# A change to a kernel

A Trainium2 kernel in raw Bass. Each change is traced through the code before it is run; then its result is given, and at the end why.

## The inputs

From the reference program:

~~~python
D_MODEL = 1024
BATCH = 1
SEQ = 1024
DEPTH = 1
DEC_BATCH = 8
DEC_SEQ = 4
PAST_LEN = 8192
PAGE_SIZE = 128
CONV_WIDTH = D_MODEL // 2
CONV_GROUPS = 4
CONV_K = 3
DN_HEADS = 4
DN_HEAD_DIM = D_MODEL // 8
DN_WIDTH = DN_HEADS * DN_HEAD_DIM
DN_CONV_K = 4
DN_CHUNK = 64
PEER_HEADS = 8
PEER_NKEYS = 128
PEER_TOPK = 16
PEER_QDIM = 128
PEER_HALF = PEER_QDIM // 2
PEER_EXPERTS = PEER_NKEYS * PEER_NKEYS
PEER_BLOCK = 256
EPS = 1e-6
SPLIT_SIZES = (CONV_WIDTH, CONV_WIDTH, CONV_WIDTH, 3 * DN_WIDTH, DN_WIDTH, DN_HEADS, DN_HEADS, 2 * D_MODEL)
IN_WIDTH = 3 * CONV_WIDTH + 4 * DN_WIDTH + 2 * DN_HEADS + 2 * D_MODEL
kernel_name = "hybrid_conv_deltanet_peer_step"
_drawn_inputs = setup_inputs
def setup_inputs(seed: int = 0) -> dict:
    key = jax.random.key(seed)
    ks = jax.random.split(key, 24)
    f32 = jnp.float32
    nrm = lambda k, shp, s: jax.random.normal(k, shp, f32) * s
    return {
        "x_prompt": nrm(ks[0], (BATCH, SEQ, D_MODEL), 1.0),
        "x_sample": nrm(ks[1], (DEC_BATCH, DEC_SEQ, D_MODEL), 1.0),
        "state_conv_a": nrm(ks[2], (DEPTH, DEC_BATCH, CONV_K - 1, CONV_WIDTH), 1.0),
        "state_conv_qkv": nrm(ks[3], (DEPTH, DEC_BATCH, DN_CONV_K - 1, 3 * DN_WIDTH), 1.0),
        "state_delta": nrm(ks[4], (DEPTH, DEC_BATCH, DN_HEADS, DN_HEAD_DIM, DN_HEAD_DIM), 0.3),
        "g_norm_mix": 1.0 + nrm(ks[5], (DEPTH, D_MODEL), 0.02),
        "w_in": nrm(ks[6], (DEPTH, D_MODEL, IN_WIDTH), D_MODEL ** -0.5),
        "w_conv_a": nrm(ks[7], (DEPTH, CONV_K, CONV_WIDTH), CONV_K ** -0.5),
        "w_conv_qkv": nrm(ks[8], (DEPTH, DN_CONV_K, 3 * DN_WIDTH), DN_CONV_K ** -0.5),
        "a_log": jnp.log(jax.random.uniform(ks[9], (DEPTH, DN_HEADS), f32, 1.0, 16.0)),
        "dt_bias": nrm(ks[10], (DEPTH, DN_HEADS), 0.1),
        "g_dn_norm": 1.0 + nrm(ks[11], (DEPTH, DN_HEAD_DIM), 0.02),
        "w_out_a": nrm(ks[12], (DEPTH, CONV_WIDTH, D_MODEL), CONV_WIDTH ** -0.5),
        "w_out_dn": nrm(ks[13], (DEPTH, DN_WIDTH, D_MODEL), DN_WIDTH ** -0.5),
        "w_o": nrm(ks[14], (DEPTH, D_MODEL, D_MODEL), D_MODEL ** -0.5),
        "g_norm_ffn": 1.0 + nrm(ks[15], (DEPTH, D_MODEL), 0.02),
        "w_query": nrm(ks[16], (DEPTH, D_MODEL, PEER_HEADS * PEER_QDIM), D_MODEL ** -0.5),
        "sub_keys": nrm(ks[17], (DEPTH, 2, PEER_HEADS, PEER_NKEYS, PEER_HALF), PEER_HALF ** -0.5),
        "expert_u": nrm(ks[18], (DEPTH, PEER_EXPERTS, D_MODEL), D_MODEL ** -0.5),
        "expert_v": nrm(ks[19], (DEPTH, PEER_EXPERTS, D_MODEL), 0.5),
        "g_norm_final": 1.0 + nrm(ks[20], (D_MODEL,), 0.02),
    }
def setup_inputs(seed=0):
    import zlib
    import numpy as np
    out = dict(_drawn_inputs(seed))
    spreads = {}
    factors = {'dt_bias': 2.712, 'g_dn_norm': 3.359, 'g_norm_final': 2.947}
    for name, (base, spread) in spreads.items():
        noise = np.random.default_rng([zlib.crc32(name.encode()), seed]).standard_normal(out[name].shape)
        drawn = base * np.exp(spread * noise) if base else spread * noise
        out[name] = __import__('jax').numpy.asarray(drawn.astype(out[name].dtype))
    for name, factor in factors.items():
        out[name] = (out[name] * factor).astype(out[name].dtype)
    return out
~~~

## The kernel

This version passes the check below. Parts that the changes do not touch are left out, as marked.

~~~python
from contextlib import ExitStack
import numpy as np
import concourse.bass as bass
from concourse import mybir
F32 = mybir.dt.float32
F32R = mybir.dt.float32r
BF16 = mybir.dt.bfloat16
F16 = mybir.dt.float16
U32 = mybir.dt.uint32
ALU = mybir.AluOpType
ACT = mybir.ActivationFunctionType
AX = mybir.AxisListType
ds = bass.ds
P = 128
D = 1024
KD = D // P
SEQ = 1024
NSEQ, SLEN = 8, 4
TS = NSEQ * SLEN
T = SEQ + TS
TH = T // 3
NT = SEQ // P
# ... lines 23 to 28 left out
NKEYS = 128
# ... lines 30 to 35 left out
GE = 4
NG = NKEYS // GE
EARLY = 2
LATE = GE - EARLY
NE = NG * EARLY
SEL_E, WM_E = 4, 2
E0 = SEL_E * (SEQ // P + 1)
GSCALE = 2.0 ** 15
WT = 48
WS = 8
# ... lines 46 to 49 left out
def constants():
# ... lines 51 to 54 left out
    def rows(x):
# ... lines 56 to 58 left out
    parts = {"ident": lo == hi, "ones": np.ones((P, P)),
# ... lines 60 to 70 left out
    parts["seqcol"] = np.tile(seq.reshape(1, -1), (P, 1))
    parts["seqrow"] = rows(seq.T)
    parts["sel"] = np.repeat(lo == np.arange(H)[None], P, axis=1)
    at, where = 0, {}
# ... lines 75 to 78 left out
CONSTANTS, CONST_AT = constants()
NCST = CONSTANTS.shape[1]
# ... lines 81 to 87 left out
def program(nc, xT, wall, small, keys, cst, histq, hista, s_in, u_blk, v_blk,
            yT, convq_out, conva_out, sp_out, ss_out, w_dram, q_dram, act_dram):
    with ExitStack() as ctx:
        def sem(name):
            return ctx.enter_context(nc.semaphore(name))
        BASE = -(-nc.sbuf_base // 64) * 64
        arena = ctx.enter_context(nc.sbuf_tensor("arena", [P, (229344 - BASE) // 4 - 8], F32))
        def at(off, name, shape, dt=F32):
            size = int(np.prod(shape[1:])) * (2 if dt in (BF16, F16) else 4)
            assert off % 4 == 0 and BASE + off + size <= 229344, (name, off, size)
            return nc.alloc_sbuf_tensor_at(name, list(shape), dt, offset=BASE + off, align_bytes=4)
        ROW = 4 * T
        XH = at(0, "XH", [P, KD, T], F32R)
        XL = at(8 * ROW, "XL", [P, KD, T], F32R)
        ring = 16 * ROW
        RAW = at(ring, "RAW", [P, 2, D])
        WH = at(ring + 8192, "WH", [P, 2, D], F32R)
        WL = at(ring + 16384, "WL", [P, 2, D], F32R)
        c0 = ring + 24576
        C = at(c0, "C", [P, NCST])
        SW = at(c0 + 4 * NCST, "SW", [P, NSMALL])
        gb_tok = at(c0 + 4 * NCST + 4 * NSMALL, "gb_tok", [P, NT + 1, 8])
        r1 = c0 + 4 * NCST + 4 * NSMALL + 288
# ... lines 111 to 116 stand in the diff
        pad = at(r1, "pad", [P, 2, PADQ])
        cy = at(r1 + 8 * PADQ, "cy", [P, 2, PADQ])
        hist = at(r1 + 16 * PADQ, "hist", [P, NQ, NSEQ, HQ])
        new_q = at(r1 + 16 * PADQ + 4 * NQ * 24, "new_q", [P, NQ, NSEQ + 1, HQ])
        ab = at(r3 + 4 * ROW, "ab", [H, 4, T])
        betaT = at(r4, "betaT", [H, T])
        sq2 = at(r1, "sq2", [P, 2, T])
        rn2 = at(r1 + 2 * ROW, "rn2", [P, 2, T])
        DN1 = at(r1, "DN1", [P, 16, 512])
        DN2 = at(r3 + 4 * ROW, "DN2", [P, 8, 512])
        S = at(r4 + ROW, "S", [P, H, P])
        SS = at(r3 + 4 * ROW, "SS", [P, NSEQ, H, P])
        kbgm = at(r1 + 12 * 2048, "kbgm", [P, H, NSEQ, TS])
        qdm = at(r1 + 14 * 2048, "qdm", [P, H, NSEQ, TS])
        gbt = at(r4 + ROW + 2112, "gbt", [P, 2, 8])
        gsc = at(r4 + ROW + 2048, "gsc", [P, 2, 4])
        ekd = at(r4 + ROW + 2080, "ekd", [P, 2, 4])
        zs = at(r1, "zs", [P, 2, T])
        on = at(r1 + 2 * ROW, "on", [P, 2, T])
# ... lines 136 to 172 left out
        gsum = small_at("gsum", [P, HP])
        iota_b = small_at("iota_b", [P, TOPK], BF16)
        dstart = small_at("dstart", [P, TOPK], BF16)
# ... lines 176 to 189 stand in the diff
        VRAW = at(r2 + 8 * ROW, "VRAW", [P, 4, GE * P])
# ... lines 191 to 197 stand in the diff
            return C[0:rows, a:a + n]
        def thirds(ap):
            return ap.rearrange("p (a b) -> p a b", a=3)
        def pset(s, rows=P):
            return PS[0:rows, 3 * s:3 * s + 3, 0:TH]
        in_c, in_x, in_w = sem("in_c"), sem("in_x"), sem("in_w")
        raw_in = [sem("raw_in0"), sem("raw_in1")]
        hi_done, lo_done, unit_done = sem("hi_done"), sem("lo_done"), sem("unit_done")
# ... lines 206 to 208 left out
        def split_hi(act, n, slot, reads, before):
            act.wait_ge(raw_in[slot], reads)
            if before is not None:
                act.wait_ge(unit_done, before)
            act.activation(WH[:, slot, :], RAW[:, slot, :], ACT.Copy).then_inc(hi_done, 1)
        def split_lo(dve, count, slot):
# ... lines 215 to 232 stand in the diff
            act.wait_ge(r["mm"], KD)
# ... lines 234 to 240 stand in the diff
                    mm = pe.matmul(PS[:, t, 0:TH], const("ones"), sq[:, k % 2, t * TH:t * TH + TH],
                                   start=k == 0, stop=k == KD - 1)
                mm.then_inc(r["mm"], 1)
        xt_done, xh_done, xl_done = sem("xt_done"), sem("xh_done"), sem("xl_done")
        def norm_act(act, base):
            for k in range(KD):
                act.wait_ge(xt_done, base + k + 1)
                act.activation(XH[:, k, :], xt[:, k % 2, :], ACT.Copy).then_inc(xh_done, 1)
        hist_in, hist_a_in, state_in = sem("hist_in"), sem("hist_a_in"), sem("state_in")
        free_q, evac_q, hist_set, conv_q, silu_q, newq_set = (sem(n) for n in (
            "free_q", "evac_q", "hist_set", "conv_q", "silu_q", "newq_set"))
        out_q, out_a, out_s = sem("out_q"), sem("out_a"), sem("out_s")
        out_y = [sem("out_y0"), sem("out_y1")]
        ab_a, ab_v, ab_p, ab_t = sem("ab_a"), sem("ab_v"), sem("ab_p"), sem("ab_t")
        l2_sq, l2_mm, l2_ln, l2_rn, l2_done = (sem(n) for n in ("l2_sq", "l2_mm", "l2_ln", "l2_rn", "l2_done"))
        zeroed = sem("zeroed")
        dn_in, dn_bc, dn_b, dn_dt, dn_eg, dn_d, dn_e, dn_f, dn_g, dn_bt, dn_x, dn_xs, dn_tt, dn_t = (sem(f"dn_{n}") for n in (
            "in", "bc", "b", "dt", "eg", "d", "e", "f", "g", "bt", "x", "xs", "tt", "t"))
        dn_ks, dn_r, dn_v, dn_vs, dn_o, dn_os, dn_ds, dn_st = (sem(f"dn_{n}") for n in (
            "ks", "r", "v", "vs", "o", "os", "ds", "st"))
        dn_m, dn_vm = sem("dn_m"), sem("dn_vm")
        free_c, silu_z, on_done, oh_h, c_hist, bc_done, bh_done, bl_done = (sem(n) for n in (
            "free_c", "silu_z", "on_done", "oh_h", "c_hist", "bc_done", "bh_done", "bl_done"))
        ol_done = sem("ol_done")
        ya_done, newa_set = sem("ya_done"), sem("newa_set")
        sig_done, y_read, m_done, mh_done, ml_done = (sem(n) for n in ("sig_done", "y_read", "m_done", "mh_done", "ml_done"))
        xr_in = [sem("xr_in0"), sem("xr_in1")]
        free_h, free_w = sem("free_h"), sem("free_w")
        keys_in, qst_in, sel_mm, sel_sc, sel_read, sel_b, sel_e, sel_g, sel_t, sel_done = (sem(f"sel_{n}") for n in (
            "keys", "q", "mm", "sc", "read", "b", "e", "g", "t", "done"))
        q_out = [sem("q_out0"), sem("q_out1")]
# ... lines 272 to 278 stand in the diff
        v_in = [sem(f"v_in{k}") for k in range(4)]
        u_hi, u_lo, u_mm, a_gelu, a_mul, a_hi, a_lo = (sem(n) for n in (
            "u_hi", "u_lo", "u_mm", "a_gelu", "a_mul", "a_hi", "a_lo"))
        v_hi, v_lo, v_mm, acc_done = (sem(n) for n in ("v_hi", "v_lo", "v_mm", "acc_done"))
        y_row = sem("y_row")
# ... lines 284 to 287 left out
        def dnh(u, k, w=P, rows=P):
            return dn(u, k)[0:rows, 0:H * w].rearrange("p (h c) -> p h c", h=H)
        def bank(b, w=P, rows=P):
            return PS[0:rows, b, 0:H * w].rearrange("p (h c) -> p h c", h=H)
# ... lines 292 to 297 stand in the diff
        LEVELS = 7
        LEVELS_S = 2
        @block.sync
        def _(sp):
            sp.dma_start(C[:, :], cst).then_inc(in_c, 16)
            sp.dma_start(SW[:, :], small).then_inc(in_w, 16)
            sp.dma_start(HID[:, :, :], xT).then_inc(in_x, 16)
            for n in range(2):
                sp.dma_start(RAW[:, n, :], wall[n]).then_inc(raw_in[n], 16)
            with sp.Fori(0, (NBLK - 3) // 2) as i:
                for r in range(2):
                    sp.wait_ge(lo_done, 2 * i + (r + 1))
                    sp.dma_start(RAW[:, r, :], wall[ds(2 * i + (r + 2), 1)].rearrange("n p c -> (n p) c")
                                 ).then_inc(raw_in[r], 16)
            sp.wait_ge(lo_done, NBLK - 2)
            sp.dma_start(RAW[:, 0, :], wall[NBLK - 1]).then_inc(raw_in[0], 16)
            for r in range(2):
                sp.sem_inc(e_out[r], 16)
            for r in range(2):
                sp.wait_ge(lo_done, NBLK - r)
                sp.dma_start(RAW[:, r, :], u_blk[r]).then_inc(e_in[r], 16)
            with sp.Fori(0, NE // 2 - 1) as i:
                for r in range(2):
# ... lines 321 to 333 stand in the diff
            sp.dma_start(GW[:, :, :], w_dram[0]).then_inc(gw_in, 16)
            for r in range(2):
                sp.wait_ge(e_out[r], 16 * (NE // 2 + 1))
            for r in range(2):
                sp.dma_start(AS[:, r, :], act_dram[r]).then_inc(as_in[r], 16)
            with sp.Fori(0, NG - 1) as i:
                for r in range(2):
                    sp.wait_ge(u_lo, 2 * i + (r + 1))
                    sp.dma_start(RAW[:, r, :], u_blk[ds(2 * i + (NE + 2 + r), 1)].rearrange("n p c -> (n p) c")
                                 ).then_inc(u_in[r], 16)
                for r in range(2):
                    sp.wait_ge(s_lo, 2 * i + (r + 1))
                    sp.dma_start(AS[:, r, :], act_dram[ds(2 * i + (2 + r), 1)].rearrange("n p c -> (n p) c")
                                 ).then_inc(as_in[r], 16)
                sp.wait_ge(a_mul, 2 * i + 2)
# ... lines 349 to 356 left out
        def _(pool):
# ... lines 358 to 398 left out
            for j in range(KD):
                if j >= 2:
                    pool.wait_ge(free_h, j + 1)
                pool.dma_start(xr[:, j % 2, :], xT[:, j, :]).then_inc(xr_in[j % 2], 16)
            pool.wait_ge(xl_done, 2 * KD)
            pool.dma_start(KEYS[:, :, :], keys).then_inc(keys_in, 16)
            pool.iota(iota_b[:, :], pattern=[[1, TOPK]], base=0, channel_multiplier=0,
# ... lines 406 to 411 left out
            pool.dma_start(qst[:, :, :], q_dram[:, :, 0:P]).then_inc(qst_in, 16)
            with pool.Fori(0, NT - 1) as i:
                pool.wait_ge(sel_mm, i + 1)
# ... lines 415 to 421 stand in the diff
                pool.wait_ge(w_out[b], 16 * (NWB // 2 + 1))
            for s in range(4):
                pool.dma_start(VRAW[:, s, :], v_blk[s]).then_inc(v_in[s], 16)
            with pool.Fori(0, 2 * NG - 1) as i:
                for s in range(4):
                    pool.wait_ge(v_lo, 4 * i + (s + 1))
                    pool.dma_start(VRAW[:, s, :], v_blk[ds(4 * i + (4 + s), 1)].rearrange("n p c -> (n p) c")
                                   ).then_inc(v_in[s], 16)
            pool.wait_ge(out_a, 16)
# ... lines 431 to 437 stand in the diff
            act.drain().then_inc(silu_q, 2)
            with act.Fori(0, NQ // 2) as i:
                for r in range(2):
                    split_hi(act, None, 1 - r, 16 * i + (16 + 16 * r), 2 * i + (r + 1))
                    act.wait_ge(newq_set, 2 * i + (r + 1))
                    act.wait_ge(unit_done, 2 * i + (r + 2))
                    act.activation(pad[:, r, HQ:HQ + 2 * TH].rearrange("p (a b) -> p a b", a=2),
                                   PS[:, 3 * r:3 * r + 2, 0:TH], ACT.Copy)
                    act.activation(pad[:, r, HQ + 2 * TH:HQ + SEQ], PS[:, 3 * r + 2, 0:SEQ - 2 * TH], ACT.Copy)
                    act.activation(
                        pad[:, r, HQ + SEQ:PADQ].rearrange("p (s c) -> p s c", s=NSEQ)[:, :, HQ:HQ + SLEN],
                        PS[:, 3 * r + 2, SEQ - 2 * TH:TH].rearrange("p (s c) -> p s c", s=NSEQ), ACT.Copy
# ... lines 450 to 490 left out
            def dn_scaled(u, n, w):
                act.wait_ge(dn_e, n)
                for h in range(H):
                    act.activation(dnh(u, VB, P, w)[:, h, :], PS[0:w, 3 * u, h * P:h * P + P], ACT.Copy,
                                   scale=gbt[0:w, u, H + h:H + h + 1])
                    ins = act.activation(dnh(u, KDEC, P, w)[:, h, :], PS[0:w, 6 + u, h * P:h * P + P], ACT.Copy,
# ... lines 497 to 547 left out
            with act.Fori(0, KD // 2) as i:
                for q in range(2):
                    for r in range(3):
# ... lines 551 to 553 left out
                        if r < 2:
                            if r == 0:
                                act.wait_ge(m_done, 2 * i + (q + 1))
                            act.wait_ge(unit_done, 8 * i + filled(B_Y + 4 * q + r))
                            act.activation(thirds(sig[:, r, :]), pset(1 - r), ACT.Sigmoid).then_inc(sig_done, 1)
            act.wait_ge(m_done, KD + 1)
            act.wait_ge(unit_done, filled(unit_of(B_O - 1)))
            for k in range(KD):
                act.activation(XH[:, k, :], HID[:, k, :], ACT.Copy).then_inc(mh_done, 1)
            with act.Fori(0, KD // 2) as i:
                for r in range(2):
# ... lines 565 to 572 stand in the diff
                n = B_WQ + j
                if n + 1 < NBLK:
                    split_hi(act, n + 1, (n + 1) % 2, 16 * ((n + 1) // 2 + 1), filled(unit_of(n - 1)))
                if j >= 2:
                    act.wait_ge(q_out[j % 2], 16 * (j // 2))
                act.wait_ge(unit_done, filled(unit_of(n)))
                act.activation(thirds(qrow[:, j % 2, :]), pset(n % 2), ACT.Copy).then_inc(free_w, 1)
            def e_split(slot, used, reads):
                act.wait_ge(e_in[slot], reads)
                act.wait_ge(e_mm, used)
                act.activation(WH[:, slot, :], RAW[:, slot, :], ACT.Copy).then_inc(e_hi, 1)
            def e_block(n, slot, reads, more=True):
                if more:
# ... lines 586 to 596 stand in the diff
            sel_scores()
            def sel_act(i, last):
                for r in range(SEL_E):
                    e_block(SEL_E * i + r, r % 2, 16 * (SEL_E // 2) * i + 16 * (r // 2 + 1))
                    if r == 0 and not last:
# ... lines 602 to 610 left out
            act.drain().then_inc(w_evac, 2)
# ... lines 612 to 642 left out
            def group_act(g, last):
                act.wait_ge(v_mm, 8 * g + 2)
                for e in range(EARLY):
                    act.wait_ge(s_mul, 2 * g + (e + 1))
                    act.activation(AH[:, e, :], AS[:, e, :], ACT.Copy).then_inc(s_hi, 1)
                for d in range(2):
                    v_split(d, 32 * g + 16, 8 * g + (d + 1))
                for c in range(LATE):
                    act.wait_ge(u_mm, 2 * g + (c + 1))
                    act.activation(thirds(AF[:, EARLY + c, :]), pset(c), ACT.Gelu).then_inc(a_gelu, 1)
                    if c == 0 and not last:
                        u_split(0, 16 * g + 32, 2 * g + 1)
                    act.wait_ge(a_mul, 2 * g + (c + 1))
                    act.activation(AH[:, EARLY + c, :], AF[:, EARLY + c, :], ACT.Copy).then_inc(a_hi, 1)
                if not last:
                    u_split(1, 16 * g + 32, 2 * g + 2)
                for d in range(2, 8):
                    v_split(d, 32 * g + 16 * (d // 4 + 1), 8 * g + (d + 1))
# ... lines 661 to 680 stand in the diff
            pe.wait_ge(ab_v, 1)
            for t in range(NT + 1):
                w = P if t < NT else TS
                for k, src in enumerate((ab[:, 3, :], betaT[:, :])):
                    mm = pe.matmul(PS[0:w, 6, 8 * t + H * k:8 * t + H * k + H], src[:, t * P:t * P + w],
                                   C[0:H, 0:H], start=True, stop=True)
            mm.then_inc(ab_p, 1)
            def norms(first, last):
                for c in range(first, last):
# ... lines 690 to 692 left out
                    for t in range(3):
                        mm = pe.matmul(PS[:, 3 * (c % 2) + t, 0:TH], const("ones"),
                                       sq2[:, c % 2, t * TH:t * TH + TH], start=True, stop=True)
                    mm.then_inc(l2_mm, 1)
            norms(0, 2 * H)
            def mm4(out, lhs, rhs, start=True, stop=True):
                for h in range(H):
                    ins = pe.matmul(out(h), lhs(h), rhs(h), start=start, stop=stop)
# ... lines 701 to 733 left out
            with pe.Fori(0, NPAIR) as i:
# ... lines 735 to 743 left out
                for u in range(2):
# ... lines 745 to 749 left out
                    for h in range(H):
                        pe.matmul(bank(3 * u)[:, h, :], S[:, h, :], dnh(u, QD)[:, h, :], start=True, stop=False)
                        mm = pe.matmul(bank(3 * u)[:, h, :], dnh(u, VN)[:, h, :], dnh(u, QKT)[:, h, :], start=False, stop=True)
# ... lines 753 to 761 left out
            for h in range(H):
                for s in range(NSEQ):
                    mm = pe.matmul(PS[0:TS, 6, h * P:h * P + P], kbgm[:, h, s, :], SS[:, s, h, :],
# ... lines 765 to 770 left out
            for h in range(H):
                for s in range(NSEQ):
                    pe.matmul(bank(0, TS)[:, h, :], SS[:, s, h, :], qdm[:, h, s, :], start=s == 0, stop=False)
                mm = pe.matmul(bank(0, TS)[:, h, :], dnh(0, VN, P, TS)[:, h, :], dnh(0, QKT, TS, TS)[:, h, :],
# ... lines 775 to 786 left out
            with pe.Fori(0, (B_Y - B_Z) // 2) as i:
                for r in range(2):
                    pe.wait_ge(lo_done, 2 * i + (B_Z + r + 1))
                    pe.wait_ge(free_c, 2 * i + (r + 1))
                    products(pe, 1 - r, 1 - r, XH, XL).then_inc(unit_done, 1)
            pe.wait_ge(ol_done, H)
            pe.wait_ge(bl_done, H)
            with pe.Fori(0, KD // 2) as i:
                for q in range(2):
                    for r in range(2):
                        pe.wait_ge(lo_done, 6 * i + (B_Y + 3 * q + r + 1))
                        pe.wait_ge(y_read, 4 * i + (2 * q + r + 1))
                        products(pe, (1 + q + r) % 2, 1 - r, XH, XL).then_inc(unit_done, 1)
                    pe.wait_ge(lo_done, 6 * i + (B_Y + 3 * q + 3))
                    pe.wait_ge(sig_done, 4 * i + (2 * q + 1))
# ... lines 802 to 842 stand in the diff
            pe.drain().then_inc(e_mm, 2)
            sel_scores(0)
# ... lines 845 to 854 stand in the diff
                    pe.wait_ge(w_evac, 12 * i + (s + 1))
                    for t in range(WS):
                        for k in range(2):
                            mm = pe.matmul(PS[:, 2 * (s % 2) + t // 4, (t % 4) * P:(t % 4) * P + P],
# ... lines 859 to 896 stand in the diff
                dve.wait_ge(r["rn"], 1)
                def low(k):
                    dve.wait_ge(xh_done, base + k + 1)
                    dve.tensor_tensor(XL[:, k, :], xt[:, k % 2, :], XH[:, k, :].bitcast(F32),
                                      ALU.subtract).then_inc(xl_done, 1)
                for k in range(KD):
                    if k >= 2:
                        dve.drain()
                    dve.scalar_tensor_tensor(out=xt[:, k % 2, :], in0=src[:, k, :],
                                             scalar=SW[:, col + k:col + k + 1], in1=rn[:, :],
                                             op0=ALU.mult, op1=ALU.mult).then_inc(xt_done, 1)
# ... lines 908 to 911 left out
            norm(HID, rms_sems["na"], S_MIX, 0)
# ... lines 913 to 915 left out
            LQ = PADQ - HQ
            with dve.Fori(0, NQ // 2) as i:
                for r in range(2):
# ... lines 919 to 922 left out
                    for t in range(HQ + 1):
# ... lines 924 to 926 left out
                        else:
                            dve.drain()
                            ins = dve.scalar_tensor_tensor(out=cy[:, r, 0:LQ], in0=pad[:, r, t:t + LQ], scalar=weight,
# ... lines 930 to 951 left out
            def dn_diff(u, n, w, sfx):
# ... lines 953 to 956 left out
                for h in range(H):
                    ins = dve.scalar_tensor_tensor(
# ... lines 959 to 989 left out
            with dve.Fori(0, NPAIR) as i:
# ... lines 991 to 1002 left out
                for u in range(2):
                    dn_residual(u, 2 * i + (u + 1), P, 2 * i + 2)
                    dve.wait_ge(dn_ds, 2 * i + (u + 1))
                    for h in range(H):
                        ins = dve.scalar_tensor_tensor(out=S[:, h, :], in0=S[:, h, :], scalar=dnh(u, EXPG)[:, h, P - 1:P],
# ... lines 1008 to 1015 left out
            for src, dst in ((KBG, kbgm), (QD, qdm)):
                for h in range(H):
                    ins = dve.tensor_tensor(dst[:, h, :, :], dnh(0, src, TS)[:, h, :].unsqueeze(1).broadcast_to([P, NSEQ, TS]),
# ... lines 1019 to 1025 left out
            for s in range(NSEQ + 1):
# ... lines 1027 to 1031 left out
                if s >= 1:
                    dve.wait_ge(dn_ds, NT + s)
                    for h in range(H):
                        last = SLEN * s - 1
                        ins = dve.scalar_tensor_tensor(
# ... lines 1037 to 1050 left out
            LA = PADA - HA
            for i in range(H):
# ... lines 1053 to 1072 left out
                for t in range(HA + 1):
# ... lines 1074 to 1077 left out
                    else:
                        ins = dve.scalar_tensor_tensor(out=ya[:, 0:LA], in0=pada[:, t:t + LA], scalar=weight,
# ... lines 1080 to 1094 left out
            with dve.Fori(0, KD // 2) as i:
                for q in range(2):
                    row = thirds(HID[:, ds(2 * i + q, 1), :].rearrange("p n t -> p (n t)"))
# ... lines 1098 to 1120 left out
            norm(HID, rms_sems["nb"], S_FFN, KD)
# ... lines 1122 to 1126 left out
            def sel_dve(i, cols):
# ... lines 1128 to 1178 left out
                def each(x):
                    return x.unsqueeze(3).broadcast_to([w, HP, TOPK, TOPK])
                def row(x):
                    return x.unsqueeze(1).unsqueeze(1).broadcast_to([w, HP, TOPK, TOPK])
# ... lines 1183 to 1195 left out
                dve.tensor_tensor(r(hot), each(r(topf)), row(const("iota16", w)), ALU.is_equal)
                dve.drain()
                dve.tensor_tensor(r(pick), r(hot), over(f2[:, :, 1, :]), ALU.mult)
# ... lines 1199 to 1202 left out
                dve.drain()
                dve.reciprocal(r(gsum), r(gsum))
                dve.drain()
# ... lines 1206 to 1221 stand in the diff
            dve.drain()
            sel_dve(NT, slice(T - P, T))
            dve.drain()
            dve.wait_ge(iota_set, 2)
            with dve.Fori(0, NWB // 2) as i:
                for s in range(2 * WT // WS):
                    cols = ds(2 * WT * i + WS * s, WS)
# ... lines 1229 to 1241 stand in the diff
            for n in range(E0 + WM_E * (NWB // 2) + 1, NE):
                e_low(n, n % 2)
            def u_low(m, slot):
                dve.wait_ge(u_hi, m)
                dve.tensor_tensor(WL[:, slot, :], RAW[:, slot, :], WH[:, slot, :].bitcast(F32), ALU.subtract).then_inc(u_lo, 1)
            def s_gated(g, e):
# ... lines 1248 to 1250 left out
                dve.tensor_tensor(AS[:, e, :], AS[:, e, :], GW[:, :, e], ALU.mult).then_inc(s_mul, 1)
            def v_low(d, s):
                dve.wait_ge(v_hi, s)
                dve.tensor_tensor(VL[:, d % 2, :], VRAW[:, d % 4, :], VH[:, d % 2, :].bitcast(F32), ALU.subtract).then_inc(v_lo, 1)
            dve.drain().then_inc(acc_done, 2)
# ... lines 1256 to 1296 left out
def kernel(x_prompt, x_sample, state_conv_a, state_conv_qkv, state_delta, g_norm_mix, w_in, w_conv_a,
# ... lines 1298 to 1301 left out
    def chunks(w, *tail):
# ... lines 1303 to 1306 left out
    at = {}
# ... lines 1308 to 1310 left out
        at[name] = w[:, o:o + n]
# ... lines 1312 to 1339 left out
    order = np.concatenate([second[:, :EARLY].ravel(), second[:, EARLY:].ravel()])
# ... lines 1341 to 1357 left out
    ins = [nc.dram_tensor(n, a.shape, F32, kind="ExternalInput").ap() for n, a in arrays.items()]
# ... lines 1359 to 1369 left out
~~~

## The check

Each version is built for the chip and then run in the instruction-level simulator with its race detector on. The run must end, and the outputs must be finite and agree with the reference within bounds. A version can fail by a data race, a semaphore race, a deadlock, NaN or inf, wrong values, a read of memory that it has not written, or a refusal by the build. The simulator fills memory that was never written with NaN and refuses most reads of bytes that still belong to an earlier tile.

## Change 1, to the kernel above

~~~diff
--- before.py
+++ after.py
@@ -111,6 +111,7 @@
         r2, r3, r4 = r1 + 8 * ROW, r1 + 16 * ROW, r1 + 24 * ROW
         HID = at(r1, "HID", [P, KD, T])
         sq = at(r3, "sq", [P, 2, T])
+        sqb = at(r2, "sqb", [P, 2, T])
         rn = at(r3 + 2 * ROW, "rn", [P, T])
         xt = at(r3 + 3 * ROW, "xt", [P, 2, T])
         QKV = at(r2, "QKV", [P, NQ, T])
@@ -176,14 +177,17 @@
         tick = small_at("tick", [P, 1])
         stg = at(r2, "stg", [P, 2, NG, WT, GE])
         oh0 = r2 + 2 * 512 * WT
-        assert o[0] <= oh0 + 8192
         IOTA = at(oh0, "IOTA", [P, NKEYS, WS], F16)
         HOT1 = at(oh0 + 2048, "HOT1", [P, 2, NKEYS, WS], F16)
-        HOT2 = at(oh0 + 6144, "HOT2", [P, NKEYS, WS], F16)
-        EG = at(oh0 + 8192, "EG", [P, 4, T], F16)
+        HOT2 = at(oh0 + 6144, "HOT2", [P, 2, NKEYS, WS], F16)
+        HOTG = at(oh0 + 10240, "HOTG", [P, 2, 2, NKEYS, WS], F16)
+        as0 = oh0 + 10240 + 8192 + 64
+        assert o[0] <= as0
+        AS = at(as0, "AS", [P, EARLY, T])
+        sqc = at(as0, "sqc", [P, 2, T])
         late = CONST_AT["upto"][0]
-        assert 4 * (NCST - late) >= 8192
-        HOTG = at(c0 + 4 * late, "HOTG", [P, 2, 2, NKEYS, WS], F16)
+        assert 4 * (NCST - late) >= 8 * T
+        EG = at(c0 + 4 * late, "EG", [P, 4, T], F16)
         AH = at(r2, "AH", [P, GE, T], F32R)
         AL = at(r2 + 4 * ROW, "AL", [P, GE, T], F32R)
         AF = at(r2 + 4 * ROW, "AF", [P, GE, T])
@@ -191,7 +195,7 @@
         VH = at(r2 + 8 * ROW + 8192, "VH", [P, 2, GE * P], F32R)
         VL = at(r2 + 8 * ROW + 12288, "VL", [P, 2, GE * P], F32R)
         GW = at(r2 + 8 * ROW + 16384, "GW", [P, T, GE])
-        AS = at(r2 + 12 * ROW + 16384, "AS", [P, EARLY, T])
+        assert r2 + 12 * ROW + 16384 <= as0
         PS = ctx.enter_context(nc.psum_tensor("PS", [P, 8, 512], F32))
         def const(name, rows=P):
             a, n = CONST_AT[name]
@@ -215,18 +219,21 @@
             dve.wait_ge(hi_done, count)
             dve.tensor_tensor(WL[:, slot, :], RAW[:, slot, :], WH[:, slot, :].bitcast(F32),
                               ALU.subtract).then_inc(lo_done, 1)
-        def products(pe, slot, s, xh, xl, chunks=range(KD), base=0, bank=None, part=slice(None)):
-            first = 3 * s if bank is None else bank
+        def products(pe, slot, s, xh, xl, chunks=range(KD), base=0, ready=None):
             steps = [(k, n, t) for k in chunks for n in range(3) for t in range(3)]
-            for k, n, t in steps[part]:
+            for k, n, t in steps:
+                if ready is not None and n == 0 and t == 0:
+                    pe.wait_ge(ready[0], ready[1] + k + 1)
                 w, x = ((WH, xh), (WH, xl), (WL, xh))[n]
-                mm = pe.matmul(PS[:, first + t, 0:TH], w[:, slot, k * P:k * P + P],
+                mm = pe.matmul(PS[:, 3 * s + t, 0:TH], w[:, slot, k * P:k * P + P],
                                x[:, k - base, t * TH:t * TH + TH],
                                start=(k == chunks[0] and n == 0), stop=(k == chunks[-1] and n == 2))
             return mm
         rms_sems = {n: {k: sem(f"{n}_{k}") for k in ("sq", "mm", "rn", "ln")} for n in ("na", "nb", "nc")}
-        def rms_act(act, src, r):
+        def rms_act(act, src, r, sq, rows=None):
             for k in range(KD):
+                if rows is not None:
+                    act.wait_ge(rows[0], rows[1] + k)
                 if k >= 2:
                     act.wait_ge(r["mm"], k - 1)
                 act.activation(sq[:, k % 2, :], src[:, k, :], ACT.Square).then_inc(r["sq"], 1)
@@ -234,7 +241,7 @@
             act.activation(thirds(rn[:, :]), pset(0), ACT.Ln, scale=1.0 / D, bias=EPS).then_inc(r["ln"], 1)
             act.wait_ge(r["ln"], 1)
             act.activation(rn[:, :], rn[:, :], ACT.Exp, scale=-0.5).then_inc(r["rn"], 1)
-        def rms_pe(pe, r):
+        def rms_pe(pe, r, sq):
             for k in range(KD):
                 pe.wait_ge(r["sq"], k + 1)
                 for t in range(3):
@@ -272,7 +279,7 @@
         e_in, e_out = [sem("e_in0"), sem("e_in1")], [sem("e_out0"), sem("e_out1")]
         e_hi, e_lo, e_mm, e_gelu = (sem(n) for n in ("e_hi", "e_lo", "e_mm", "e_gelu"))
         iota_set = sem("iota_set")
-        w_hot, w_mm, w_evac = sem("w_hot"), sem("w_mm"), sem("w_evac")
+        w_second, w_hot, w_mm, w_evac = sem("w_second"), sem("w_hot"), sem("w_mm"), sem("w_evac")
         w_out = [sem("w_out0"), sem("w_out1")]
         u_in, gw_in, as_in = [sem("u_in0"), sem("u_in1")], sem("gw_in"), [sem("as_in0"), sem("as_in1")]
         s_mul, s_hi, s_lo = sem("s_mul"), sem("s_hi"), sem("s_lo")
@@ -292,6 +299,8 @@
         def seqs(buf, base, k, first, n):
             return buf[:, base:base + NSEQ * (SLEN + k)].rearrange(
                 "p (s c) -> p s c", s=NSEQ)[:, :, first:first + n]
+        def e_bank(slot, t):
+            return PS[:, (6 + slot, 4, 5)[t], 0:TH]
         KST, VST, GBC, DIFF, DT, EXPG, KB, KBG, QD, MT, QKT, KDEC = range(12)
         X, VN, TM, BT, RES, TTR, VB = VST, VST, GBC, DIFF, DIFF, DT, KB
         NPAIR = NT // 2
@@ -321,13 +330,13 @@
                     sp.wait_ge(e_lo, 2 * i + (r + 1))
                     sp.dma_start(RAW[:, r, :], u_blk[ds(2 * i + (r + 2), 1)].rearrange("n p c -> (n p) c")
                                  ).then_inc(e_in[r], 16)
-                    sp.wait_ge(e_gelu, 2 * i + (r + 2))
+                    sp.wait_ge(e_gelu, 6 * i + (3 * r + 6))
                     sp.dma_start(act_dram[ds(2 * i + r, 1)].rearrange("n p c -> (n p) c"), AS[:, r, :]
                                  ).then_inc(e_out[r], 16)
             for r in range(2):
                 sp.wait_ge(e_lo, NE - 1 + r)
                 sp.dma_start(RAW[:, r, :], u_blk[NE + r]).then_inc(u_in[r], 16)
-                sp.wait_ge(e_gelu, NE + r)
+                sp.wait_ge(e_gelu, 3 * (NE - 1 + r))
                 sp.dma_start(act_dram[NE - 2 + r], AS[:, r, :]).then_inc(e_out[r], 16)
             for b in range(2):
                 sp.wait_ge(w_out[b], 16 * (NWB // 2 + 1))
@@ -415,7 +424,7 @@
                 pool.dma_start(qst[:, :, :], q_dram[:, :, ds(P * i + P, P)]).then_inc(qst_in, 16)
             pool.wait_ge(sel_mm, NT)
             pool.dma_start(qst[:, :, :], q_dram[:, :, T - P:T]).then_inc(qst_in, 16)
-            pool.wait_ge(sel_done, NT + 1)
+            pool.wait_ge(sel_done, NT + 2)
             pool.iota(IOTA[:, :, :], pattern=[[1, NKEYS], [0, WS]], base=0, channel_multiplier=0,
                       allow_small_or_imprecise_dtypes=True).then_inc(iota_set, 1)
             for b in range(2):
@@ -431,7 +440,7 @@
         @block.scalar
         def _(act):
             act.wait_ge(in_x, 16)
-            rms_act(act, HID, rms_sems["na"])
+            rms_act(act, HID, rms_sems["na"], sq)
             norm_act(act, 0)
             split_hi(act, 0, 0, 16, None)
             act.drain().then_inc(free_q, 2)
@@ -565,8 +574,7 @@
                     nxt = B_O + r + 1
                     split_hi(act, None, nxt % 2, 16 * i + 16 * (nxt // 2 + 1),
                              2 * i + filled(unit_of(B_O) + r - 1))
-            act.wait_ge(free_h, KD + 2)
-            rms_act(act, HID, rms_sems["nb"])
+            rms_act(act, HID, rms_sems["nb"], sqb, (free_h, 3))
             norm_act(act, KD)
             act.drain().then_inc(free_w, 2)
             for j in range(HP):
@@ -586,11 +594,12 @@
                     e_split(1 - slot, n + 2, reads + 16 * slot)
                 act.wait_ge(e_out[slot], reads)
                 act.wait_ge(e_mm, n + 3)
-                act.activation(thirds(AS[:, slot, :]), PS[:, 5:8, 0:TH], ACT.Gelu).then_inc(e_gelu, 1)
+                for t in (1, 2, 0):
+                    act.activation(AS[:, slot, t * TH:t * TH + TH], e_bank(slot, t), ACT.Gelu).then_inc(e_gelu, 1)
             def sel_scores():
                 act.activation(sc[:, :, :].rearrange("p (b n) k -> p b (n k)", b=4), PS[:, 0:4, :],
                                ACT.Copy).then_inc(sel_sc, 1)
-            act.drain().then_inc(e_gelu, 1)
+            act.drain().then_inc(e_gelu, 3)
             act.wait_ge(unit_done, filled(unit_of(NBLK - 1)))
             e_split(0, 2, 16)
             act.wait_ge(sel_mm, 1)
@@ -661,20 +670,18 @@
             with act.Fori(0, NG - 1) as g:
                 group_act(g, False)
             group_act(NG - 1, True)
-            act.wait_ge(acc_done, 8 * NG + 2)
-            rms_act(act, HID, rms_sems["nc"])
+            rms_act(act, HID, rms_sems["nc"], sqc, (acc_done, 8 * (NG - 1) + 3))
         @block.tensor
         def _(pe):
             pe.drain().then_inc(unit_done, 1)
             pe.wait_ge(in_c, 16)
-            rms_pe(pe, rms_sems["na"])
-            pe.wait_ge(xl_done, KD)
+            rms_pe(pe, rms_sems["na"], sq)
             pe.wait_ge(rms_sems["na"]["rn"], 1)
             with pe.Fori(0, NQ // 2) as i:
                 for r in range(2):
                     pe.wait_ge(lo_done, 2 * i + (r + 1))
                     pe.wait_ge(free_q, 2 * i + (r + 1))
-                    products(pe, r, r, XH, XL).then_inc(unit_done, 1)
+                    products(pe, r, r, XH, XL, ready=(xl_done, 0) if r == 0 else None).then_inc(unit_done, 1)
             pe.wait_ge(lo_done, B_AB + 1)
             pe.wait_ge(free_q, B_AB + 1)
             products(pe, 0, 0, XH, XL).then_inc(unit_done, 1)
@@ -802,41 +809,51 @@
                     products(pe, (1 + q) % 2, 1, BH, BL, range(0, H)).then_inc(unit_done, 1)
                     pe.wait_ge(sig_done, 4 * i + (2 * q + 2))
                     products(pe, (1 + q) % 2, 0, OH, OL, range(H, KD), H).then_inc(unit_done, 1)
-            pe.wait_ge(ml_done, KD)
             with pe.Fori(0, KD // 2) as i:
                 for r in range(2):
                     pe.wait_ge(lo_done, 2 * i + (B_O + r + 1))
                     pe.wait_ge(free_h, 2 * i + (r + 1))
-                    products(pe, 1 - r, 1 - r, XH, XL).then_inc(unit_done, 1)
-            rms_pe(pe, rms_sems["nb"])
-            pe.wait_ge(xl_done, 2 * KD)
+                    products(pe, 1 - r, 1 - r, XH, XL, ready=(ml_done, 0) if r == 0 else None).then_inc(unit_done, 1)
+            pe.wait_ge(free_h, KD + 2)
+            rms_pe(pe, rms_sems["nb"], sqb)
+            pe.wait_ge(rms_sems["nb"]["rn"], 1)
             with pe.Fori(0, HP // 2) as i:
                 for r in range(2):
                     pe.wait_ge(lo_done, 2 * i + (B_WQ + r + 1))
                     pe.wait_ge(free_w, 2 * i + (r + 1))
-                    products(pe, 1 - r, 1 - r, XH, XL).then_inc(unit_done, 1)
+                    products(pe, 1 - r, 1 - r, XH, XL, ready=(xl_done, KD) if r == 0 else None).then_inc(unit_done, 1)
             def sel_scores(n):
                 pe.wait_ge(qst_in, 16 * n + 16)
                 for h in range(HP):
                     mm = pe.matmul(PS[:, h // 2, (h % 2) * 256:(h % 2) * 256 + 256], qst[:, h, :],
                                    KEYS[:, h, :], start=True, stop=True)
                 mm.then_inc(sel_mm, 1)
-            def e_block(n, slot, part=slice(None)):
-                if not part.start:
-                    pe.wait_ge(e_lo, n + 1)
-                    pe.wait_ge(e_gelu, n + 1)
-                mm = products(pe, slot, 0, XH, XL, bank=5, part=part)
-                if part.stop is None:
+            STEPS = [(0, p, t) for t in range(3) for p in range(3)] + [
+                (k, p, t) for k in range(1, KD) for p in range(3) for t in range(3)]
+            def e_block(n, slot, first=0, last=len(STEPS)):
+                for at_step in range(first, last):
+                    k, p, t = STEPS[at_step]
+                    if at_step == 0:
+                        pe.wait_ge(e_lo, n + 1)
+                    if k == 0 and p == 0 and t > 0:
+                        pe.wait_ge(e_gelu, 3 * n + t)
+                    w, x = ((WH, XH), (WH, XL), (WL, XH))[p]
+                    mm = pe.matmul(e_bank(slot, t), w[:, slot, k * P:k * P + P], x[:, k, t * TH:t * TH + TH],
+                                   start=(k == 0 and p == 0), stop=(k == KD - 1 and p == 2))
+                if last == len(STEPS):
                     mm.then_inc(e_mm, 1)
             def sel_pe(i, last):
                 for r in range(SEL_E):
                     e_block(SEL_E * i + r, r % 2)
                     if r == 0 and not last:
                         pe.wait_ge(sel_sc, i + 1)
+                        pe.wait_ge(sel_done, i + 1)
                         sel_scores(i + 1)
+                if not last:
+                    pe.wait_ge(sel_sc, i + 2)
                 pe.wait_ge(sel_g, i + 1)
                 for k, x in enumerate((e1, e2, gate)):
-                    mm = pe.matmul(PS[:, 4, k * P:k * P + P], x[:, :], const("ident"), start=True, stop=True)
+                    mm = pe.matmul(PS[:, 0, k * P:k * P + P], x[:, :], const("ident"), start=True, stop=True)
                 mm.then_inc(sel_t, 1)
             pe.wait_ge(keys_in, 16)
             pe.wait_ge(free_w, HP + 2)
@@ -845,10 +862,10 @@
             with pe.Fori(0, NT) as i:
                 sel_pe(i, False)
             sel_pe(NT, True)
-            pe.wait_ge(sel_done, NT + 1)
+            pe.wait_ge(sel_done, NT + 2)
             pe.drain().then_inc(w_mm, 2)
             parts = 2 * WT // WS
-            each = KD * 9 * WM_E // parts
+            each = len(STEPS) * WM_E // parts
             with pe.Fori(0, NWB // 2) as i:
                 for s in range(parts):
                     pe.wait_ge(w_hot, 12 * i + (s + 1))
@@ -859,38 +876,40 @@
                                            HOT1[:, s % 2, :, t], HOTG[:, s % 2, k, :, t], start=k == 0, stop=k == 1)
                     mm.then_inc(w_mm, 1)
                     e, v = divmod(s, parts // WM_E)
-                    stop = None if v == parts // WM_E - 1 else each * (v + 1)
-                    e_block(WM_E * i + (E0 + e), e, slice(each * v, stop))
+                    e_block(WM_E * i + (E0 + e), e, each * v, each * (v + 1))
             for n in range(E0 + WM_E * (NWB // 2), NE):
                 e_block(n, n % 2)
-            pe.wait_ge(e_gelu, NE + 1)
+            pe.wait_ge(e_gelu, 3 * NE + 3)
             pe.drain().then_inc(v_mm, 2)
             def group_pe(g):
                 for c in range(LATE):
                     pe.wait_ge(u_lo, 2 * g + (c + 1))
                     pe.wait_ge(acc_done, 8 * g + (c + 1))
                     products(pe, c, c, XH, XL).then_inc(u_mm, 1)
-                for d in range(8):
-                    pe.wait_ge(v_lo, 8 * g + (d + 1))
-                    if d < 2:
-                        pe.wait_ge(a_gelu, 2 * g + (d + 1))
-                    else:
-                        pe.wait_ge(acc_done, 8 * g + (d + 1))
-                    for c in range(GE):
-                        if d == 0 and c == 0:
-                            pe.wait_ge(s_lo, 2 * g + EARLY)
-                        if d == 0 and c >= EARLY:
-                            pe.wait_ge(a_lo, 2 * g + (c - EARLY + 1))
-                        for n, (w, x) in enumerate(((VH, AH), (VH, AL), (VL, AH))):
-                            for t in range(3):
-                                mm = pe.matmul(PS[:, 3 * (d % 2) + t, 0:TH], w[:, d % 2, c * P:c * P + P],
-                                               x[:, c, t * TH:t * TH + TH],
-                                               start=(c == 0 and n == 0), stop=(c == GE - 1 and n == 2))
-                    mm.then_inc(v_mm, 1)
+                order = [(d, c) for cs in (range(GE - 1), (GE - 1,)) for d in range(2) for c in cs]
+                order += [(d, c) for d in range(2, 8) for c in range(GE)]
+                for d, c in order:
+                    if c == 0:
+                        pe.wait_ge(v_lo, 8 * g + (d + 1))
+                        if d < 2:
+                            pe.wait_ge(a_gelu, 2 * g + (d + 1))
+                        else:
+                            pe.wait_ge(acc_done, 8 * g + (d + 1))
+                    if d == 0 and c == 0:
+                        pe.wait_ge(s_lo, 2 * g + EARLY)
+                    if d == 0 and c >= EARLY:
+                        pe.wait_ge(a_lo, 2 * g + (c - EARLY + 1))
+                    for n, (w, x) in enumerate(((VH, AH), (VH, AL), (VL, AH))):
+                        for t in range(3):
+                            mm = pe.matmul(PS[:, 3 * (d % 2) + t, 0:TH], w[:, d % 2, c * P:c * P + P],
+                                           x[:, c, t * TH:t * TH + TH],
+                                           start=(c == 0 and n == 0), stop=(c == GE - 1 and n == 2))
+                    if c == GE - 1:
+                        mm.then_inc(v_mm, 1)
             with pe.Fori(0, NG) as g:
                 group_pe(g)
-            pe.wait_ge(acc_done, 8 * NG + 2)
-            rms_pe(pe, rms_sems["nc"])
+            pe.wait_ge(acc_done, 8 * NG + 1)
+            rms_pe(pe, rms_sems["nc"], sqc)
         @block.vector
         def _(dve):
             def norm(src, r, col, base):
@@ -1206,16 +1225,17 @@
                 dve.tensor_tensor(g3, g3, r(gsum).unsqueeze(2).broadcast_to([w, HP, TOPK]), ALU.mult).then_inc(sel_g, 1)
                 e_low(SEL_E * i + 4, 0)
                 dve.wait_ge(sel_t, n)
-                dve.tensor_copy(EG[:, 0, cols], PS[:, 4, 0:w])
-                dve.tensor_copy(EG[:, 1, cols], PS[:, 4, P:P + w])
-                dve.tensor_scalar(EG[:, 2, cols], PS[:, 4, 2 * P:2 * P + w], GSCALE, None, ALU.mult)
-                dve.drain()
-                dve.scalar_tensor_tensor(out=EG[:, 3, cols], in0=PS[:, 4, 2 * P:2 * P + w], scalar=GSCALE,
+                dve.tensor_copy(EG[:, 0, cols], PS[:, 0, 0:w])
+                dve.tensor_copy(EG[:, 1, cols], PS[:, 0, P:P + w])
+                dve.tensor_scalar(EG[:, 2, cols], PS[:, 0, 2 * P:2 * P + w], GSCALE, None, ALU.mult)
+                dve.drain()
+                dve.scalar_tensor_tensor(out=EG[:, 3, cols], in0=PS[:, 0, 2 * P:2 * P + w], scalar=GSCALE,
                                          in1=EG[:, 2, cols], op0=ALU.mult, op1=ALU.subtract).then_inc(sel_done, 1)
             dve.wait_ge(iota_set, 1)
             dve.tensor_tensor(dstart[:, 1:TOPK], const("start16")[:, 1:TOPK], const("start16")[:, 0:TOPK - 1], ALU.subtract)
             dve.tensor_copy(dstart[:, 0:1], const("start16")[:, 0:1])
             e_low(0, 0)
+            dve.drain().then_inc(sel_done, 1)
             with dve.Fori(0, NT) as i:
                 dve.drain()
                 sel_dve(i, ds(P * i, P))
@@ -1229,13 +1249,12 @@
                     def row(k):
                         return EG[:, k, cols].unsqueeze(1).broadcast_to([P, NKEYS, WS])
                     dve.wait_ge(w_mm, 12 * i + (s + 1))
+                    dve.tensor_tensor(HOT2[:, s % 2], IOTA[:, :, :], row(1), ALU.is_equal).then_inc(w_second, 1)
                     dve.tensor_tensor(HOT1[:, s % 2], IOTA[:, :, :], row(0), ALU.is_equal)
-                    dve.tensor_tensor(HOT2[:, :, :], IOTA[:, :, :], row(1), ALU.is_equal)
-                    dve.drain()
+                    dve.wait_ge(w_second, 12 * i + (s + 1))
                     for k in range(2):
-                        ins = dve.tensor_tensor(HOTG[:, s % 2, k], HOT2[:, :, :], row(2 + k), ALU.mult)
+                        ins = dve.tensor_tensor(HOTG[:, s % 2, k], HOT2[:, s % 2], row(2 + k), ALU.mult)
                     ins.then_inc(w_hot, 1)
-                    dve.drain()
                     if s % 6 == 3:
                         e = s // 6
                         e_low(WM_E * i + (E0 + 1 + e), 1 - e)
~~~

### Trace

1. The diff in order.
 - `sqb` at r2, beside `sq`.
 - HOT2 gets two slots. HOTG moves to oh0+10240. AS and `sqc` go to as0. EG goes into the C tail.
 - `products` gets `ready` and loses `bank` and `part`.
 - `rms_act` and `rms_pe` take `sq`, and `rms_act` per-row waits.
 - `w_second` is added.
 - `e_bank` puts an e block in banks 6+slot, 4, 5.
 - SP waits on `e_gelu` are rescaled. Pool waits `sel_done` NT+2.
 - ACT raises `e_gelu` three times per block, and three at the start.
 - PE per-row waits replace whole waits, for na, B_O and WQ.
 - PE e steps are reordered. Transposes move to bank 0, with new `sel_done` and `sel_sc` waits.
 - `group_pe` puts c=3 of d=0,1 later. The nc norm starts earlier.
 - DVE reads bank 0, adds one `sel_done`, and swaps drains for `w_second`.

2. Space. ROW = 4224, oh0 = r2+49152. IOTA 2048, HOT1 4096 to 6144, HOT2 4096 to 10240, HOTG 8192 to 18432, plus 64: as0 = r2+67648. The GW end, r2+12*4224+16384 = r2+67072, is below it. AS ends at r2+76096 against r2+75520 before, a growth of 576 bytes. EG needs 4*1056*2 = 8448 = 8*T, which is what the new assert asks. Where `iota16` and `start16` stand in C relative to `upto` is left out, so EG over the tail cannot be settled there.

3. `ready` waits. In na, k=0 waits `xl_done` 1 and k=7 waits 8; r=1 follows on the same queue. In WQ the base is KD, so 9 to 16. PE waits `rn` first, so bank 0-2 writes follow ACT's Ln read of `pset(0)`. In B_O, `ml_done` >= 1 implies `mh_done` >= 1, hence `m_done` KD+1, so the B_Y readers are finished. These orders hold.

4. Norm nb. `free_h` starts at 2 (the pool's j+1 for row j-2 agrees), so row k is ready at 3+k, which matches `(free_h, 3)`. PE waits KD+2 = 10, all rows, before banks 0-2. What else lies at r2 during B_O is left out.

5. Norm nc. `acc_done` starts at 2, and row k of the last group brings 8(NG-1)+3+k, as written. PE waits 8*NG+1, row 6's evacuation from banks 0-2; row 7 uses banks 3-5. Could `sqc` overwrite AS still in use? The first `acc_done` of that group follows PE's d=0 products, which waited `s_lo`. AS is dead by then.

6. Selection on bank 0. `sel_done` is 1 after the initial drain. At i=0 PE waits `sel_done` 1 and writes scores 1 into banks 0-3, then `sel_sc` 2, then transposes to bank 0. At i=1 it waits `sel_done` 2, so DVE has read bank 0 for i=0. At the last trip, i=8, no `sel_done` wait exists, but `sel_g` 9 comes from DVE after its i=7 reads; the Trainium skill gives VectorE as strict FIFO. The total is 1+9 = 10 = NT+2. This closes.

7. e banks in PE. Count of `e_gelu`: 3 at the start, then 3 per block, so after block m it is 3m+6. Block n, t=1 waits 3n+1: block n-1's first gelu, bank 4. t=2 waits 3n+2: bank 5. What guards bank 6+slot at t=0, last read by the gelu of block n-2? Block n's `e_lo` comes from the ACT split, which the printed `e_block` issues for n+1 ahead of its own gelu. The split of n thus follows block n-2's gelus on the ScalarE queue, strict FIFO by the Trainium skill's PSUM page. The t=0 bank is guarded. The final PE wait 3*NE+3 equals 3(NE-1)+6, all blocks.

8. W phase. parts = 12, each = 72*2/12 = 12, six parts per block covering 0..72. The wait steps 3 and 6 fall in part v=0. W uses banks 0-3 and e uses 4-7: disjoint. HOT2 slot s%2 is reused at s+2, after `w_second` and program order. HOTG's write waits for HOT2 through `w_second` 12i+s+1. HOT1 precedes HOTG on the same engine, whose last write raises `w_hot`. This holds.

9. `group_pe` order: (0,0..2), (1,0..2), (0,3), (1,3), then d=2..7. The `v_mm` increments still come in d order, and d=1 writes banks 3-5 after `a_gelu` 2g+2. Its c=2 relies on the `a_lo` wait made by d=0. Starting d=1 early needs `v_lo` 8g+2, whose split ACT issues before the LATE loop. No cycle.

10. SP reading AS. Block m goes to AS[:, m%2] and is complete at 3m+6. In the loop, m = 2i+r waits `6 * i + (3 * r + 6)` = 3m+6. Trip i=0: 6 and 9. A middle trip i=10: 66 and 69, for m=20,21. NE = 32*2 = 64, so the last trip is i=30: 186 for m=60, and 189 for m=61. All match.

11. The tail: `sp.wait_ge(e_gelu, 3 * (NE - 1 + r))` before `sp.dma_start(act_dram[NE - 2 + r], AS[:, r, :])`. For r=0, m=62: it waits 189, while block 62 is complete at 3*62+6 = 192. For r=1, m=63: it waits 192 and needs 195. The value 189 is the very one that the last loop trip already waited for, for block 61. The removed line waited NE+r = m+2, exact for the old count of one per block.

12. Does another wait close it? The SP wait just before is `e_lo` NE-1+r, 63 for r=0: the low part of block 62's weights, which comes before PE's block 62 and so before its gelu. The `u_in` DMA adds nothing. ACT's `e_out` wait before the gelu only covers the previous store from that slot, block 60. The three writes `AS[:, slot, t*TH:...]` by ACT and the DMA read of AS[:, 0] are ordered by nothing, on every schedule; slot 1 is likewise open. The DMA may also carry block 60's activations into act_dram[62], and block 61's into act_dram[63], but the race detector meets the unordered pair first.

13. Weighing. Steps 3 to 9 close apart from left-out placements. Step 11 is a shortfall of one whole block, with no other guard printed. The forecast is a data race on AS between ACT's Gelu writes for blocks 62 and 63 and SP's tail stores; wrong values would be the secondary effect.

Verdict before the run: it fails with a data race (chance of passing: 4 in 100).

### Result

The version failed with a data race.

~~~text
RaceCondition: Single-core race (core 0)
WRITE(AS_122) without proper synchronization with prior op READ(AS_122) that updates e_out0 to 528, but this WRITE only waited on e_out0 >= 512. The prior op is SDMA packets on HWDGE queue of SP (qSPDynamicHW) engines 0,1,2,3,4,5,6,7,8,9,10,11,12,13,14,15 (#199 on engine 0).
Prior Instruction I-223 :  SP DMACopy wait:S[e_gelu]>=189 out=[dt.float32@activations_set+8380416:[[1056, 128], [1, 1056]]] in=[dt.float32@AS_122_set:[[2112, 128], [1, 1056]]] queue=qSPDynamicHW mode=Copy oob_is_err=True cce_op=AluOpType.bypass single_packet=False ant_dge_precooked=True  update:S[e_out0]+=16
Current Instruction I-1384 : ACT Activation wait:S[e_mm]>=65 out=[dt.float32@AS_122_set+352:[[2112, 128], [1, 352]]] in=[dt.float32@PS_set+2048:[[4096, 128], [1, 352]], 0, 1, 0] func=ActivationFunctionType.Gelu  update:S[e_gelu]++1
~~~

## Trying a fix

Step 11 found this. I-223 is the tail store with r=0: offset 8380416 is block 62, wait 189. I-1384 is block 62's first Gelu, t=1 at AS+352, `e_mm` 65. A store needs 3m+6; with m = NE-2+r that is 3*(NE+r), for both slots.

~~~diff
--- before.py
+++ after.py
@@ -337,5 +337,5 @@
                 sp.wait_ge(e_lo, NE - 1 + r)
                 sp.dma_start(RAW[:, r, :], u_blk[NE + r]).then_inc(u_in[r], 16)
-                sp.wait_ge(e_gelu, 3 * (NE - 1 + r))
+                sp.wait_ge(e_gelu, 3 * (NE + r))
                 sp.dma_start(act_dram[NE - 2 + r], AS[:, r, :]).then_inc(e_out[r], 16)
             for b in range(2):
~~~

The tail stores now wait for 192 and 195, when all three Gelu parts of blocks 62 and 63 are counted. The final count is also 195, so the wait can be met, and no Gelu of these blocks waits for its own store. No space changes. What remains is the part of the run after the e blocks, with the reordered `group_pe` and the nc norm on `sqc`; their counts close in print, but left-out lines keep some risk. Chance of passing: 88 in 100.

The patched version passed the check.

The patched version passes, with both tail stores waiting 192 and 195; it was not run on a chip. The patch cures the fault and adds no more order than the stores need, since a store may start only after the third Gelu of its block. It gives up no part of the change. The run raised nothing against the later `group_pe` and nc norm, which the forecast left at some risk.

## Why change 1 failed

The rule is in the code: ACT's opening drain adds 3 to `e_gelu` and each block adds 3, so a store of block m needs 3m+6. Before the change the drain and each block added 1, and the tail's `NE + r` was exactly m+2.

A chip would be harmed: the Trainium skill's DMA page makes the issuing sequencer's semaphore wait the ordering, so stale or mixed AS rows can reach `act_dram`. Wrong values are likely there, not run.

The trace in hindsight. Steps 11 and 12 decided it, and both hold. The message confirms step 12's account of the `e_out` wait, and it names slot 0 alone; slot 1 follows from the arithmetic of step 11, and the patch mends both. Step 2's doubt about EG over the constants tail, and step 4's about the bytes at r2 during B_O, rested on left-out lines. The patched version keeps both placements and passes, so the simulator raised no objection to them; that settles nothing about the chip. The stale `act_dram` rows of step 12 stay likely: the race detector stopped the failing run before the outputs were compared.

To carry over. When a change alters how many increments a semaphore gets per block, recompute every wait on it from start value plus count per block, the peeled tail after a loop included. Where the loop's last wait is exact for its own block, an equal wait on the tail's store of the next block is one block short.
